# A change to a kernel

A Trainium2 kernel in raw Bass. Each change is traced through the code before it is run; then its result is given, and at the end why.

## The inputs

From the reference program:

~~~python
D_MODEL = 1024
BATCH = 1
SEQ = 256
DEPTH = 1
GRID_W = 64
CTX_LEN = 256
HEAD_DIM = 128
N_Q_HEADS = 8
N_KV_HEADS = 2
Q_PER_KV = N_Q_HEADS // N_KV_HEADS
Q_BLOCK = 128
ROPE_THETA = 10000.0
GLA_HEADS = 4
GLA_DK = D_MODEL // (2 * GLA_HEADS)
GLA_DV = D_MODEL // GLA_HEADS
GLA_GATE_RANK = 16
GLA_GATE_NORM = 16.0
GLA_CHUNK = 64
D_FF = 4 * D_MODEL
EPS = 1e-6
IN_SIZES = (
    N_KV_HEADS * HEAD_DIM,
    N_KV_HEADS * HEAD_DIM,
    GLA_HEADS * GLA_DK,
    GLA_HEADS * GLA_DV,
    GLA_GATE_RANK,
    GLA_GATE_RANK,
    N_Q_HEADS * HEAD_DIM,
    GLA_HEADS * GLA_DK,
    GLA_HEADS * GLA_DV,
    D_MODEL,
    D_MODEL,
)
N_CTX_GROUPS = 6
D_IN = int(sum(IN_SIZES))
IN_OFFSETS = tuple(int(o) for o in np.cumsum(IN_SIZES)[:-1])
CTX_COLS = int(sum(IN_SIZES[:N_CTX_GROUPS]))
N_MIXERS = 2
MLSTM_HEADS = 4
MLSTM_DK = 128
MLSTM_DV = D_MODEL // MLSTM_HEADS
MLSTM_CHUNK = 128
QK_WIDTH = MLSTM_HEADS * MLSTM_DK
V_WIDTH = MLSTM_HEADS * MLSTM_DV
PLE_DIM = 256
def setup_inputs(seed=0):
    out = dict(first_inputs(seed))
    for name, value in second_inputs(seed + 1).items():
        if name != "x":
            out[name + "_2"] = value
    return out
def setup_inputs(seed=0):
    import zlib
    import numpy as np
    out = dict(_drawn_inputs(seed))
    spreads = {}
    factors = {'norm1': 8.0,
     'q_norm': 39.29,
     'k_norm': 37.984,
     'b_gk_fwd': 8.0,
     'w_gk_bwd': 2.804,
     'b_gk_bwd': 8.0,
     'gla_norm': 22.524,
     'norm2': 17.589,
     'norm_ple_2': 200.0,
     'ple_gate_b_2': 200.0,
     'norm_mix_2': 44.96,
     'norm_mlp_2': 8.0,
     'mlstm_head_norm_2': 64.0,
     'p_2': 8.0,
     'mlstm_b_gates_2': 4.643,
     'ple_w_2': 8.0,
     'ple_gate_w_2': 8.0}
    for name, (base, spread) in spreads.items():
        noise = np.random.default_rng([zlib.crc32(name.encode()), seed]).standard_normal(out[name].shape)
        drawn = base * np.exp(spread * noise) if base else spread * noise
        out[name] = jnp.asarray(drawn.astype(out[name].dtype))
    for name, factor in factors.items():
        out[name] = (out[name] * factor).astype(out[name].dtype)
    return out
~~~

## The kernel

This version passes the check below. Parts that the changes do not touch are left out, as marked.

~~~python
from contextlib import ExitStack
import concourse.bass as bass
from concourse import mybir
import numpy as np
F32 = mybir.dt.float32
F32R = mybir.dt.float32r
U8 = mybir.dt.uint8
I32 = mybir.dt.int32
NO_SIGN = 0x7FFFFFFF
ALU = mybir.AluOpType
ACT = mybir.ActivationFunctionType
AX = mybir.AxisListType.X
P = 128
# ... lines 14 to 16 left out
TT = T // P
NC = 512
RAW = 4
EPS = 1e-6
# ... lines 21 to 25 left out
QK_SCALE = float(HD) ** -0.5
GATE_NORM = 16.0
# ... lines 28 to 33 left out
MIXER1 = ["gk", "gq", "kv", "gv0", "gv1", "aq0", "aq1", "ga0", "go0", "go1", "ga1", "wba0", "wba1", "gg0", "gg1",
          "wbg0", "wbg1", "wo0", "wo1"]
# ... lines 36 to 75 left out
class Plan:
# ... lines 77 to 84 left out
    def woven(self, n, side=(), ada=None):
        parts = [(g, q) for g in range(len(group_kinds(n))) for q in range(pieces(n, g))]
        rounds, cuts, sums = (((0, 3, 6, 9), (1, 4, 7, 10), ()) if len(parts) == 16 else
                              ((0, 2, 3, 5), (1, 3, 4, 6), ()) if ada is None else
                              ((0, 1, 2, 3), (1, 2, 3, 4), (4, 5, 6, 7)))
        after = SPLIT[SPLIT_AT[n] + 1]
        done = 0
        for i, (g, q) in enumerate(parts):
            self.steps.append(("mm", n, g, q))
            if i in rounds:
                self.steps.append(("round", after, rounds.index(i)))
            upto = (i + 1) * len(side) // len(parts)
            for s in side[done:upto]:
                self.steps += s if isinstance(s, list) else [s] if s else []
            done = upto
            if i in cuts:
                self.steps.append(("cut", after, cuts.index(i)))
            if i in sums:
                self.steps.append(("ada", ada, sums.index(i)))
            if q == pieces(n, g) - 1:
                self.steps.append(("evac", n, g))
                if g == 0:
                    for m in self.sums:
                        self.steps += [("mm", m, 0, 0), ("evac", m, 0)]
                    self.sums = []
        if ada is not None:
            self.sums = [f"ada{ada}"]
# ... lines 112 to 160 left out
def mixer1_plan():
# ... lines 162 to 168 left out
                ("turn", "n1", (2, 3)), ("mm", "gq", 0, 2), ("mm", "gq", 0, 3), ("evac", "gq", 0)])
    p.steps += p.group("gk", 2) + [("evac", "gk", 2), ("prepare",), ("mm", "gk", 3, 0), ("ada", 6, 0), ("mm", "gk", 3, 1),
                                   ("ada", 6, 1), ("mm", "gk", 3, 2), ("ada", 6, 2), ("mm", "gk", 3, 3), ("evac", "gk", 3),
                                   ("ada", 6, 3)]
    p.steps += [("mm", "lr", 0, 0), ("round", "kv", 0), ("cut", "kv", 0), ("evac", "lr", 0), ("round", "kv", 1),
                ("cut", "kv", 1), ("mm", "gq", 1, 0), ("gate", 0), ("round", "kv", 2), ("mm", "gq", 1, 1), ("log_decay", 0),
                ("cut", "kv", 2), ("round", "kv", 3), ("mm", "gq", 1, 2), ("cut", "kv", 3), ("mm", "gq", 1, 3),
                ("evac", "gq", 1)]
    p.sums = ["ada6"]
    lv, att = level_steps(), [("att", i) for i in range(N_ATT + 3)]
    parts = len(lv) / 7
    a, b, c = (round(parts * i) for i in (2, 4, 6))
    p.woven("kv", lv[:a])
    p.woven("gv0", lv[a:b])
    p.woven("gv1", lv[b:c])
    k, q = ([("rope", x, i) for i in range(5)] for x in "kq")
    p.woven("aq0", lv[c:] + [k[0], k[1]])
    gs = [("gstate", j) for j in range(6)]
    p.woven("aq1", [gs[0], k[2], gs[1], k[3], gs[2], k[4], gs[3], q[0]])
    p.woven("ga0", [gs[4], q[1], gs[5], None, q[2], ("qkturn", 0), q[3]])
    p.woven("go0", [None, att[0], ("qkturn", 1), att[1], None] + att[2:6], ada=7)
    p.woven("go1", att[6:14], ada=8)
    out = out_steps()
    p.woven("ga1", att[14:] + [("gosilu",), ("sigmoid", "ga0"), ("explog",), ("gomul",)], ada=9)
    p.woven("wba0", out[:9], ada=4)
    p.woven("wba1", [("sigmoid", "ga1"), ("explog",)] + out[9:18], ada=5)
    p.woven("gg0", out[18:] + [("merge", "gla", h, 5) for h in range(2)])
    p.woven("gg1", [("merge", "gla", h, 5) for h in range(2, 4)] + [("sigmoid", "gg0")], ada=10)
    p.sums = []
    p.steps += [("sigmoid", "gg1"), ("explog",)]
# ... lines 199 to 205 stand in the diff
def mixer2_plan():
    last = lambda j, t: ("last", "a", j, t)
    p = Plan([("round", "mq", 0), ("cut", "mq", 0), ("round", "mq", 1), ("cut", "mq", 1), ("round", "mq", 2),
              ("round", "mq", 3), last(0, 0), last(0, 1), last(1, 0), ("turn", "n3", (0, 1)), ("added", "a", 1, 0),
              last(1, 1), ("cut", "mq", 2)])
    a, b, c, d = ([("mhead", x, h) for h in range(GH)] for x in "abcd")
    sq = [("msq", h) for h in range(GH)]
    m = [{i: ("merge", "mix", h, i) for i in range(2, 6)} for h in range(GH)]
    gates = lambda i: ("mgates", i)
    p.steps += [("mm", "mq", 0, 0), ("mm", "mq", 0, 1), ("turn", "n3", (2, 3)), ("cut", "mq", 3), ("round", "mk", 0), ("mm", "mq", 1, 0),
                ("mm", "mq", 1, 1), ("norm", "n3"), ("round", "mk", 1), ("cut", "mk", 0), ("mm", "mq", 0, 2),
                ("cut", "mk", 1), ("mm", "mq", 0, 3), ("evac", "mq", 0), gates(0), ("mm", "mq", 1, 2), ("round", "mk", 2),
                ("cut", "mk", 2), ("round", "mk", 3), ("cut", "mk", 3), gates("t"), ("mm", "mq", 1, 3), ("evac", "mq", 1)]
    p.woven("mk", [None, gates(1), None, gates(2), None, None, None, gates(3)])
    p.woven("mv0", [None, a[0], None, None, b[0], a[1], None, None])
    p.woven("mo0", [c[0], [d[0], b[1]], None, sq[0], a[2], c[1], d[1], sq[1]])
    p.woven("mv1", [b[2], ("mnorm", 0), ("sigmoid", "mo0"), ("explog",), m[0][2], a[3], m[0][3], m[1][2], m[0][4],
                    m[1][3], m[1][4]])
    p.woven("mo1", [m[0][5], c[2], d[2], b[3], sq[2], c[3], d[3], m[1][5], sq[3]])
    o, e = "wmo0", "wmo1"
    half = lambda i: [("round", e, i), ("cut", e, i)]
    p.steps += [("mm", o, 0, 0), ("mnorm", 1), half(0)[0], ("mm", o, 1, 0), ("sigmoid", "mo1"), half(0)[1],
                ("explog",), m[2][2], m[3][2], half(1)[0], ("mm", o, 0, 1), ("mm", o, 1, 1), half(1)[1],
                ("mm", e, 0, 0), m[2][3], m[2][4], ("mm", e, 1, 0), m[3][3], m[3][4], m[2][5], ("mm", e, 0, 1), m[3][5],
                ("mm", e, 1, 1)]
    p.steps += half(2) + half(3)
    p.steps += [("mm", o, 0, 2), ("mm", o, 0, 3), ("evac", o, 0), ("mm", o, 1, 2), ("mm", o, 1, 3), ("evac", o, 1),
                ("round", "bu0", 0), ("cut", "bu0", 0), ("round", "bu0", 1), ("mm", e, 0, 2), ("mm", e, 0, 3),
                ("evac", e, 0), ("turn", "n4", (0, 1)), ("cut", "bu0", 1), ("mm", e, 1, 2), ("mm", e, 1, 3), ("evac", e, 1)]
    return p.steps
# ... lines 236 to 249 left out
DVE_READS = ("wba0", "wba1", "wbg0", "wbg1", "wo0", "wo1", "wmo0", "wmo1", "pg0", "pg1", "ada6", "ada7",
# ... lines 251 to 253 left out
    _e = "dve" if _k[0] in DVE_READS else "act"
    EVAC[_k] = (_e, 1 + sum(e == _e for e, _ in EVAC.values()))
ADA_ORDER = [s[1] for s in PLAN1 if s[0] == "ada" and s[2] == 0] + [11]
CUTS1 = [("pw", s[1]) if s[0] == "pcut" else (s[1] if s[0] == "cut" else f"ada{s[1]}", s[2])
         for s in PLAN1 if s[0] in ("cut", "ada", "pcut")]
CUTS = list(CUTS1)
for _n in SPLIT[SPLIT_AT["au1"]:]:
    CUTS += [("ada11", j) for j in range(4) if _n == "ad7"] + [(_n, j) for j in range(UNITS_OF[_n])]
UNIT = {u: i for i, u in enumerate(CUTS)}
UNIT_AT = {n: UNIT[n, 0] for n, j in CUTS}
N_UNITS = len(CUTS)
TURNS = ["n0", "n1", "n2", "n3", "n4", "n5"]
TURN_AT = {n: i for i, n in enumerate(TURNS)}
SHIFTED = ("n0", "n1", "n2")
BLOCKS = [(n, b) for n in ("n0", "n1") for b in range(4)]
BLOCKS += [(n, b) for n in TURNS[2:] for b in range(4)]
BLOCK_AT = {k: i for i, k in enumerate(BLOCKS)}
Y_AT, _y = {}, [0, 0]
for _n, _b in BLOCKS:
    _e = 1 if _n in SHIFTED and _b % 2 else 0
    _y[_e] += 1
    Y_AT[_n, _b] = (_e, _y[_e])
HEADS_OF = {x: [f"{x}{h}" for h in range(GH)] for x in ("gla", "mix")}
STAT_AT = {n: i for i, n in enumerate(["n0", "n1", "k", "q"] + HEADS_OF["gla"] + ["n2", "n3", "mix0", "mix1"]
                                      + ["n4", "n5"])}
MERGED = {"gla": 0, "mix": GH}
SIGMOIDS = ["ga0", "ga1", "gg0", "gg1", "mo0", "mo1"]
SQ_AT = {n: i for i, n in enumerate(["n0", "n1", "n2", "n3", "n4", "n5"])}
RES_AT = {"n2": 0, "n3": 4, "n4": 8, "n5": 12, "out": 16}
PIECES = [(t, j) for j in range(2) for t in range(TT)]
OUT_PIECES = [(t, j) for t in range(TT) for j in range(2)]
# ... lines 285 to 290 stand in the diff
N_FIRST, N_PARAMS = 3, 9
def build(nc, a, out):
    with ExitStack() as ctx:
        def sb(name, shape, dt=F32):
            return ctx.enter_context(nc.sbuf_tensor(name, shape, dt))
        def sem(name):
            return ctx.enter_context(nc.semaphore(name))
        raw = sb("raw", [P, RAW, 2, NC])
        w_hi = sb("w_hi", [P, 2, 8, NC], F32R)
        w_lo = sb("w_lo", [P, 2, 8, NC], F32R)
        act_hi = sb("act_hi", [P, KC, 2 * T], F32R)
        act_lo = sb("act_lo", [P, KC, 2 * T], F32R)
        small_hi = sb("small_hi", [P, 512], F32R)
        small_lo = sb("small_lo", [P, 768], F32R)
        pick = sb("pick", [P, 16])
        pick_r = sb("pick_r", [P, GH], F32R)
        small = sb("small", [P, 512])
        res = sb("res", [P, TT, D])
        arena = sb("arena", [P, 16, 1024])
        rows = sb("rows", [P, 2, D])
        cols = sb("cols", [P, N_COLS])
        mods = sb("mods", [P, 48, 2])
        gains = sb("gains", [P, 3, KC])
        rope = sb("rope", [P, TT, 2, HD])
        consts = sb("consts", [P, 6, P])
        lvl_mask = sb("lvl_mask", [P, N_LVL - 1, P], U8)
        stat = sb("stat", [P, 8, 16])
        mg = sb("mg", [P, 10, 16])
        gate_row = sb("gate_row", [P, 16])
        silu_c = sb("silu_c", [P, KC, 2])
# ... lines 321 to 433 left out
        group_done = sem("group_done")
        evac_act, evac_dve = sem("evac_act"), sem("evac_dve")
        dve_chain, act_chain = sem("dve_chain"), sem("act_chain")
        silu_sig, silu_ready, mods_ready = sem("silu_sig"), sem("silu_ready"), sem("mods_ready")
        row_out, row_turned = sem("row_out"), sem("row_turned")
        ada_sum_done = sem("ada_sum_done")
        gain_ready = sem("gain_ready")
        sq_act, var_ready, guess_ready = sem("sq_act"), sem("var_ready"), sem("guess_ready")
        norm_ready = sem("norm_ready")
        turned, turn_y_dve, turn_y_act, turn_hi, turn_done = (
            sem("turned"), sem("turn_y_dve"), sem("turn_y_act"), sem("turn_hi"), sem("turn_done"))
        roped, qkt_done, qkt_act, qkt_dve = (sem(n) for n in ("roped", "qkt_done", "qkt_act", "qkt_dve"))
        q_sq = sem("q_sq")
        score_done, nmax_ready, exp_done, prob_ready = (
            sem("score_done"), sem("nmax_ready"), sem("exp_done"), sem("prob_ready"))
        pt_done, pt_evac, ot_done, ot_hi, ot_lo = (
            sem("pt_done"), sem("pt_evac"), sem("ot_done"), sem("ot_hi"), sem("ot_lo"))
        go_sig, gomul_done, sig_ready = sem("go_sig"), sem("gomul_done"), sem("sig_ready")
        gs_mm, gs_ln, gs_g, gs_cum, gs_exp, gs_kd, gs_out, gs_copy = (
            sem(n) for n in ("gs_mm", "gs_ln", "gs_g", "gs_cum", "gs_exp", "gs_kd", "gs_out", "gs_copy"))
        gx_mm, gx_ln, gx_g, gx_scan, gx_eq, gx_qin = (
            sem(n) for n in ("gx_mm", "gx_ln", "gx_g", "gx_scan", "gx_eq", "gx_qin"))
        lv_arg, lv_exp, lv_z, lv_mm, lv_put = (sem(n) for n in ("lv_arg", "lv_exp", "lv_z", "lv_mm", "lv_put"))
        gout_done, gout_evac = sem("gout_done"), sem("gout_evac")
        head_sq, head_ready, head_turned, head_y, head_hi, head_lo = (
            sem(n) for n in ("head_sq", "head_ready", "head_turned", "head_y", "head_hi", "head_lo"))
        y_ready, y_turned, y_hi, y_lo = sem("y_ready"), sem("y_turned"), sem("y_hi"), sem("y_lo")
        res_ready = sem("res_ready")
        hid_done, relu_done, hsq_done, hhi_done, hlo_done = (
            sem(n) for n in ("hid_done", "relu_done", "hsq_done", "hhi_done", "hlo_done"))
# ... lines 464 to 469 stand in the diff
                             "mg_mt", "mg_md", "mg_em"))
        pick_ready, mg_hi, mg_lo, mh_bc, mh_arg, mh_exp, mh_s, mh_sd, mh_num, mh_out = (
            sem(n) for n in ("pick_ready", "mg_hi", "mg_lo", "mh_bc", "mh_arg", "mh_exp", "mh_s", "mh_sd", "mh_num", "mh_out"))
        pg_sig = sem("pg_sig")
        out_dve, out_act, stored = sem("out_dve"), sem("out_act"), sem("stored")
        sq_out, out_scale, x_gained = sem("sq_out"), sem("out_scale"), sem("x_gained")
        block = ctx.enter_context(nc.Block())
        def wait_cut(eng, u):
            eng.wait_ge(unit_cut, u + 1)
        def wait_block(eng, name, b):
            e, count = Y_AT[name, b]
            eng.wait_ge(turn_y_act if e else turn_y_dve, count)
        def gain_shift(name):
            return {"n0": (gains[:, 0], mods[:, 0:KC, 0]), "n1": (gains[:, 1], mods[:, 0:KC, 1]),
                    "n2": (gains[:, 2], mods[:, 24:32, 0])}[name]
        def wait_landed(eng, round_, slot):
            eng.wait_ge(raw_in[slot], 16 * round_ + 16)
        def wait_used(eng, n):
            if n[1] == "u":
                eng.wait_ge(hid_done, UP0[n[0]] + 2 * int(n[2:]) + 2)
            elif n[1] == "d":
                eng.wait_ge(down_done, (FF_STEPS - 1) * "ab".index(n[0]) + int(n[2:]) + 1)
            else:
                last = len(group_kinds(n)) - 1
                eng.wait_ge(group_done, GROUP_AT[n, last] + 1)
        @block.sync
        def _(sp):
            stream = a["stream"]
            for p in range(EARLY_UNITS):
                if p >= 9:
                    sp.wait_ge(strips_done, p - 8)
                sp.dma_start(early_unit(p), a["early"][p]).then_inc(ada_in[p], 16)
                if p == 7:
                    for u in (0, 1):
                        sp.dma_start(raw[:, u], stream[u]).then_inc(raw_in[u], 16)
            for u in (2, 3):
                sp.wait_ge(strips_done, u + 6)
                sp.dma_start(raw[:, u], stream[u]).then_inc(raw_in[u], 16)
            sp.dma_start(ctx_in, a["ctx"].rearrange("a (t p) n -> p (a t) n", p=P)).then_inc(ctx_loaded, 16)
            first = RAW
            rounds = (N_UNITS - first) // RAW
            with sp.Fori(0, rounds) as i:
                for s in range(RAW):
                    wait_cut(sp, RAW * i + (first - RAW + s))
                    sp.dma_start(raw[:, s], stream[RAW * i + (first + s)]).then_inc(raw_in[s], 16)
            for u in range(first + rounds * RAW, N_UNITS):
                wait_cut(sp, u - RAW)
                sp.dma_start(raw[:, u % RAW], stream[u]).then_inc(raw_in[u % RAW], 16)
            for t in range(TT):
                sp.wait_ge(out_dve, t + 1)
                sp.dma_start(out[0, t * P:(t + 1) * P, 0:NC], x_out[:, t, 0:NC]).then_inc(stored, 16)
            sp.wait_ge(stored, 32 * TT)
        @block.gpsimd
        def _(pool):
            def cuts(tiles):
                for n in tiles:
                    if CUTS[UNIT_AT[n] - 1][0] not in POOL_CUTS:
                        wait_cut(pool, UNIT_AT[n] - 1)
                    for j in range(UNITS_OF[n]):
                        u, at = UNIT_AT[n] + j, slice(2 * j, 2 * j + 2)
# ... lines 530 to 535 stand in the diff
            for target, name in ((small[:, 0:384], "small"), (wgk, "wgk"), (rope[:, :, :, :], "rope"),
                                 (mask_in, "lvl_mask"), (lr_x[4 * RANK:4 * RANK + 1, :], "ones_row")):
                pool.dma_start(target, a[name]).then_inc(params_in, 16)
            for target, name in ((qk_row[:, 0, :], "q_norm"), (qk_row[:, 1, :], "k_norm"), (gate_row[:, :], "b_gates")):
                pool.dma_start(target, a[name].partition_broadcast(P)).then_inc(params_in, 16)
            pool.wait_ge(ot_done, N_ATT)
            for r in range(4):
                pool.dma_start(b_rows[32 * r:32 * r + 1, :], a["b_rows"][r:r + 1, :]).then_inc(b_rows_in, 16)
# ... lines 544 to 549 stand in the diff
            pool.dma_start(fin_row, a["norm_final"].partition_broadcast(P)).then_inc(late_in, 16)
            pool.dma_start(bias_row, a["ple_b"].partition_broadcast(P)).then_inc(late_in, 16)
            pool.wait_ge(late_in, 32)
            pool.wait_ge(res_ready, RES_AT["out"] + 2)
            pool.tensor_tensor(x_out[:, 0, NC:D], res[:, 0, NC:D], fin_row[:, NC:D], ALU.mult).then_inc(x_gained, 1)
        @block.tensor
        def _(pe):
            def product(o, w, x, x_cols, n_cols, start, stop, feature_major=False, shared=False):
                wh, wl = w[0][:, n_cols], w[1][:, n_cols]
                xh, xl = x[0][:, x_cols], x[1][:, x_cols]
                pairs = ((xl, wh), (xh, wh), (xh, wl))
                for m, (xs, ws) in enumerate(pairs):
                    left, right = (ws, xs) if feature_major else (xs, ws)
                    last = pe.matmul(o, left, right, start=start and m == 0, stop=stop and m == 2,
                                     skip_group_check=shared)
                return last
            def keep_awake(bank, n, columns=NC):
                moving = consts[:, 0:4, :].rearrange("p m n -> p (m n)")[:, 0:columns]
                for _ in range(n):
                    pe.matmul(bank[:, 0:columns], ident, moving, start=True, stop=True)
            def chunk(n, k):
                ts = SPLIT_AT[n] % 2
                return (w_hi[:, ts, k], w_lo[:, ts, k])
            def acts(k):
                return (act_hi[:, k], act_lo[:, k])
            def ada_fin(o, tile):
                pe.wait_ge(ada_sum_done, ADA_ORDER.index(tile) + 1)
                return pe.matmul(o[:, :], ones, ada_sum, start=True, stop=True)
            def mm(n, g, q):
                kind, which = group_kinds(n)[g]
# ... lines 580 to 625 left out
                elif kind == "a":
                    for k in (2 * q, 2 * q + 1):
                        if g == 0 and k % 2 == 0:
                            wait_chunks(k)
                        if n == "wo0" and k % 4 == 0:
# ... lines 631 to 655 left out
            def turn(name, quarters=range(4)):
                i = TURN_AT[name]
                source = res if name in SCALED_LATER else x_norm2 if name == "n2" else x_norm
                if name == "n3" and quarters[0] == 0:
                    pe.wait_ge(relu_done, UP0["b"])
                for b in quarters:
# ... lines 662 to 667 left out
                    elif b < TT or name == "n2":
# ... lines 669 to 944 left out
            def m_head(part, h):
                if part == "a":
# ... lines 947 to 957 left out
                    head = pick_r[0:GH, h:h + 1].broadcast_to([GH, P])
# ... lines 959 to 1020 left out
            for step in PLAN1 + [("mlp", "a")] + PLAN2 + [("mlp", "b")] + PLAN3:
# ... lines 1022 to 1048 left out
                elif kind == "mlp":
                    mlp(step[1], {"a": "n2", "b": "n4"}[step[1]])
# ... lines 1051 to 1055 left out
        def _(act):
# ... lines 1057 to 1077 left out
            def evac(n, g):
# ... lines 1079 to 1091 left out
                scale = 1.0
# ... lines 1093 to 1100 left out
                elif n in ("gk", "gq", "mq", "mk"):
                    o = {"gk": gk_x, "gq": gq_x, "mq": mq_t, "mk": mk_t}[n][:, 2 * which:2 * which + 2, :]
                    i = pair_view
                    scale = QK_SCALE if n == "gq" else 1.0
                elif n in ("gv0", "gv1"):
                    if (n, g) == ("gv0", 0):
                        act.wait_ge(masks_ready, 1)
                    o = gv[:, which, int(n[2]) * NC:(int(n[2]) + 1) * NC]
                elif n == "kv":
                    o = kv[:, which, :]
                elif n in ("ga0", "ga1", "gg0", "gg1"):
                    if n == "gg0" and which == 0:
                        act.wait_ge(gomul_done, 1)
                    if n == "ga0" and which == 0:
                        act.wait_ge(gs_kd, GH)
                    o = gate_of(n)[:, which, :]
                elif n == "pw":
                    t, j = which
                    o = pw_out[:, t, j * NC:(j + 1) * NC]
                else:
                    target = {"aq": q_in, "go": go_x, "mo": mo}.get(n[:2])
                    if n[0] == "m":
                        act.wait_ge(mr_ready, 1)
                        scale = stat[:, 2, which:which + 1]
                    if n[:2] == "mv":
                        h = 2 * int(n[2])
                        o, i = mv[:, which, h:h + 2, 0:DV], bank[:, :].rearrange("p (h e) -> p h e", h=2)
                    else:
                        o = target[:, which, int(n[2]) * NC:(int(n[2]) + 1) * NC]
                act.activation(o, i, ACT.Copy, scale=scale).then_inc(evac_act, 1)
            def square_sum(name, source):
                i = SQ_AT[name]
                if i > 0:
                    act.wait_ge(var_ready, STAT_AT[name])
                for n, (t, j) in enumerate(PIECES):
# ... lines 1136 to 1146 stand in the diff
                act.activation(stat[:, 6, s], stat[:, 3, s], ACT.Exp, scale=-0.5).then_inc(guess_ready, 1)
            def square_out(i):
                t, j = OUT_PIECES[i]
                if i == 0:
                    act.wait_ge(var_ready, STAT_AT["n5"] + 1)
                for p, (lo, hi) in enumerate(OUT_HALVES[i]):
                    act.wait_ge(res_ready, RES_AT["out"] + i + p + 1)
                    c = 2 * t + j + p
                    act.activation(junk[:, i % 2 * NC + lo:i % 2 * NC + hi], res[:, t, j * NC + lo:j * NC + hi],
                                   ACT.Square, accum_out=stat[:, 4, c:c + 1]).then_inc(sq_out, 1)
            def rows_out(t):
                act.wait_ge(out_scale, t + 1)
                if t == 0:
                    act.wait_ge(x_gained, 1)
                act.activation(x_out[:, t, NC:D], x_out[:, t, NC:D], ACT.Copy,
                               scale=stat[:, 6, t:t + 1]).then_inc(out_act, 1)
                act.wait_ge(out_act, t + 1)
                act.dma_start(out[0, t * P:(t + 1) * P, NC:D], x_out[:, t, NC:D]).then_inc(stored, 16)
            def turn(name, quarters=range(4)):
                i, y = TURN_AT[name], turn_y
                half = T if name == "n1" else 0
                for b in quarters:
                    if name in SHIFTED and b % 2 == 0:
                        gain, shift = gain_shift(name)
                        act.wait_ge(turned, 4 * i + b + 2)
                        if name == "n1":
                            act.wait_ge(turn_done, BLOCK_AT["n0", b + 1] + 1)
                        act.wait_ge(gain_ready, {"n0": 1, "n1": 2, "n2": 5}[name] + (b if name != "n2" else 0))
                        for k in range(4):
                            at = 4 * (b // TT) + k
                            ins = act.activation(y[:, b + 1, k], psum[5 + b][:, k * P:(k + 1) * P], ACT.Identity,
                                                 scale=gain[:, at:at + 1], bias=shift[:, at:at + 1])
# ... lines 1179 to 1182 left out
            def attention(i):
# ... lines 1184 to 1194 left out
                if i < N_ATT:
# ... lines 1196 to 1199 left out
                    act.activation(prob[:, i % 3, :], psum[4 + i % 2][:, :], ACT.Exp, bias=stat[:, 0, i:i + 1],
                                   scale=q_scale[:, 0, at:at + 1], accum_out=stat[:, 1, i:i + 1]).then_inc(exp_done, 1)
            def log1p_exp(o, i, done, n):
                chain(act.activation(o, i, ACT.Abs))
                chain(act.activation(o, o, ACT.Exp, scale=-1.0))
                act.activation(o, o, ACT.Ln, bias=1.0).then_inc(done, 1)
            def gla_state(j):
# ... lines 1207 to 1212 left out
                if 0 <= h < GH:
# ... lines 1214 to 1216 left out
                    act.activation(gs_b.rearrange("p t d n -> p (t d n)"), psum[5][:, :], ACT.Exp,
                                   scale=1.0 / GATE_NORM).then_inc(gs_exp, 1)
# ... lines 1219 to 1227 left out
            def gla_keep(h):
                act.wait_ge(lv_arg, (h + 1) * N_LVL)
                act.activation(gx_b[h % 2], gx_b[h % 2], ACT.Exp, scale=1.0 / GATE_NORM).then_inc(gx_eq, 1)
            def gla_level(s):
                n = s + 1
                if n < N_ITEMS and n % PER_HEAD > 0:
# ... lines 1234 to 1237 left out
                    for m in range(2):
                        ins = act.activation(gx_z[k % 3][:, m].rearrange("p (n h t) -> p n h t", h=2, t=LEVELS[k % N_LVL]),
                                             crossed(gx_d[k % 2], m, LEVELS[k % N_LVL]), ACT.Exp,
                                             scale=(2 * m - 1) / GATE_NORM)
                    ins.then_inc(lv_exp, 1)
            def gla_out(h):
# ... lines 1244 to 1248 left out
                if h >= 1:
                    act.wait_ge(var_ready, STAT_AT[f"gla{h}"])
                for t in range(TT):
                    b = psum[7][:, t * DV:(t + 1) * DV]
                    ins = act.activation(b, b, ACT.Square, accum_out=stat[:, 4, t:t + 1])
# ... lines 1254 to 1266 left out
            def head_squares(h):
                act.wait_ge(mh_out, h + 1)
                if h == 0:
                    act.wait_ge(var_ready, STAT_AT["mix0"])
                for t in range(TT):
                    ins = act.activation(slots(10)[:, t * DV:(t + 1) * DV], head_of("mix", h)[:, t, :], ACT.Square,
                                         accum_out=stat[:, 4, 2 * h + t:2 * h + t + 1])
# ... lines 1274 to 1287 left out
            def hidden(tag, i, c):
# ... lines 1289 to 1294 left out
                for g in range(2):
# ... lines 1296 to 1298 left out
                    act.activation(act_hi[:, 4 * c + 2 * g:4 * c + 2 * g + 2, T:2 * T],
                                   hid_r[:, g].rearrange("p (b t) -> p b t", b=2), ACT.Square).then_inc(hhi_done, 1)
# ... lines 1301 to 1332 left out
            def m_gates(part):
# ... lines 1334 to 1339 left out
                elif part == 3:
# ... lines 1341 to 1343 left out
                    act.activation(mg[:, 9, :], mg[:, 8, :], ACT.Exp, scale=-1.0).then_inc(mg_em, 1)
            def m_head(part, h):
                if part == "a":
                    act.wait_ge(mh_arg, h + 1)
                    act.activation(m_d, m_d, ACT.Exp, scale=-1.0).then_inc(mh_exp, 1)
# ... lines 1349 to 1353 left out
            for step in PLAN1 + [("mlp", "a")] + PLAN2 + [("mlp", "b")] + PLAN3:
# ... lines 1355 to 1383 left out
                elif kind == "pcut":
# ... lines 1385 to 1394 left out
                elif kind == "rope":
                    if step[1] == "q" and step[2] % 2 == 0:
# ... lines 1397 to 1400 left out
                        for t in range(TT):
                            half = slice(j * NC, (j + 1) * NC)
                            act.activation(slots(14 + t)[:, half], q_in[:, t, half], ACT.Square).then_inc(q_sq, 1)
# ... lines 1404 to 1441 left out
                elif kind == "mlp":
                    mlp(step[1], {"a": "n2", "b": "n4"}[step[1]])
# ... lines 1444 to 1452 left out
        def _(dve):
# ... lines 1454 to 1472 left out
            def ada(tile, j):
# ... lines 1474 to 1478 left out
                for k in range(2):
# ... lines 1480 to 1483 left out
                    if j > 0 and k == 0:
                        wait_cut(dve, UNIT[n, j - 1])
                    ins = dve.scalar_tensor_tensor(out=ada_sum, in0=w, scalar=c, in1=ada_sum, op0=ALU.mult,
                                                   op1=ALU.add)
                    if k == 0:
                        chain(ins)
                    else:
                        ins.then_inc(unit_cut, 1)
                if j == 3:
                    wait_cut(dve, u)
                    if tile in GT_TILES:
                        r = 32 * GT_TILES.index(tile)
                        dve.wait_ge(b_rows_in, 64)
                        dve.tensor_tensor(ada_sum[r:r + 1, :], ada_sum[r:r + 1, :], b_rows[r:r + 1, :],
                                          ALU.add).then_inc(ada_sum_done, 1)
                    else:
                        dve.tensor_copy(stat[:, 7, 15:16], ada_sum[:, 0:1]).then_inc(ada_sum_done, 1)
            def rstd_start(n, width, at=0):
                dve.tensor_scalar(stat[:, 5, at:at + n], stat[:, 4, at:at + n], 1.0 / width, EPS, ALU.mult,
                                  ALU.add).then_inc(var_ready, 1)
            def rstd_finish(name, n, at=0):
                v, y, w = (stat[:, r, at:at + n] for r in (5, 6, 7))
                dve.wait_ge(guess_ready, STAT_AT[name] + 1)
                chain(dve.tensor_tensor(w, y, y, ALU.mult))
                chain(dve.tensor_tensor(w, w, v, ALU.mult))
                chain(dve.tensor_scalar(w, w, -0.5, 1.5, ALU.mult, ALU.add))
                chain(dve.tensor_tensor(y, y, w, ALU.mult))
            def rstd(name, n, width, at=0):
                rstd_start(n, width, at)
                rstd_finish(name, n, at)
# ... lines 1514 to 1519 stand in the diff
                if name == "n1":
                    dve.wait_ge(turned, 4)
                    dve.wait_ge(ctx_loaded, 16)
                norm_sums(name, source)
                if name in SCALED_LATER:
                    return
                if name == "n2":
                    for b in range(TT):
                        norm_quarter(b)
                    return
                for t in range(TT):
                    dve.tensor_scalar(x_norm[:, t, :], source[:, t, :], stat[:, 6, t:t + 1], None,
                                      ALU.mult).then_inc(norm_ready, 1)
            def norm_quarter(b):
                t, half = b % TT, slice(b // TT * NC, (b // TT + 1) * NC)
                dve.tensor_scalar(x_norm2[:, t, half], res[:, t, half], stat[:, 6, t:t + 1], None,
                                  ALU.mult).then_inc(norm_ready, 1)
            def turn(name, quarters=range(4)):
                i, y = TURN_AT[name], turn_y
                half = T if name == "n1" else 0
                if name in SHIFTED:
                    gain, shift = gain_shift(name)
                else:
                    at = {"n3": C_MIX, "n4": C_MLP, "n5": C_PLE}[name]
                    gain = cols[:, at:at + KC]
                def lo(b):
                    dve.wait_ge(turn_hi, BLOCK_AT[name, b] + 1)
                    c = half + (b % TT) * P
                    s = slice(4 * (b // TT), 4 * (b // TT) + 4)
                    lo_part(act_lo[:, s, c:c + P], y[:, b], act_hi[:, s, c:c + P]).then_inc(turn_done, 1)
                for b in quarters:
# ... lines 1551 to 1555 left out
                    if name in SHIFTED:
                        for k in range(4):
                            at = 4 * (b // TT) + k
                            ins = dve.tensor_scalar(y[:, b, k], psum[4 + b][:, k * P:(k + 1) * P], gain[:, at:at + 1],
                                                    shift[:, at:at + 1], ALU.mult, ALU.add)
                    else:
                        s = slice(4 * (b // TT), 4 * (b // TT) + 4)
                        src = psum[4 + b][:, :].rearrange("p (k t) -> p k t", k=4)
                        ins = dve.tensor_tensor(y[:, b], src, gain[:, s].unsqueeze(2).broadcast_to([P, 4, P]), ALU.mult)
# ... lines 1565 to 1567 left out
                    if name == "n2" and b == 0:
# ... lines 1569 to 1579 left out
            def evac(n, g):
# ... lines 1581 to 1587 left out
                if kind == "fin":
                    c, s = 4 * int(n[3:]), stat[:, 7, 0:4]
                    chain(dve.tensor_reduce(s, bank[:, :].rearrange("p (b k) -> p b k", b=4), AX, ALU.add))
                    dve.tensor_tensor(mods[:, c:c + 4, 0], s, cols[:, C_ADA + c:C_ADA + c + 4],
                                      ALU.add).then_inc(evac_dve, 1)
# ... lines 1593 to 1596 left out
                elif n[:3] == "wbg":
# ... lines 1598 to 1604 left out
                    dve.tensor_tensor(y, y, ga_half[j][:, which, :], ALU.add).then_inc(y_ready, 1)
# ... lines 1606 to 1611 left out
                elif n[:3] == "wmo":
                    half = slice(int(n[3]) * NC, (int(n[3]) + 1) * NC)
                    dve.tensor_tensor(res[:, which, half], res[:, which, half], bank[:, :],
                                      ALU.add).then_inc(evac_dve, 1)
                    dve.wait_ge(evac_dve, count)
                    dve.tensor_copy(stat[:, 7, 14:15], res[:, which, half][:, 0:1]).then_inc(res_ready, 1)
                else:
# ... lines 1619 to 1623 left out
                    for lo, hi in OUT_HALVES[i]:
                        dve.scalar_tensor_tensor(out=e_[:, lo:hi], in0=bank[:, lo:hi], scalar=stat[:, 6, which:which + 1],
                                                 in1=bias_row[:, j * NC + lo:j * NC + hi], op0=ALU.mult,
                                                 op1=ALU.add).then_inc(evac_dve, 1)
# ... lines 1628 to 1636 left out
            def add_res(t, half, x):
                dve.tensor_tensor(res[:, t, half], res[:, t, half], x, ALU.add).then_inc(res_ready, 1)
            def rope_keys(part):
# ... lines 1640 to 1643 left out
                g = qk_row[:, 1, :].unsqueeze(1).broadcast_to([P, KVH, HD])
                if part < 2:
                    for t in (2 * part, 2 * part + 1):
                        chain(dve.tensor_tensor(a_, heads[t], heads[t], ALU.mult))
                        chain(dve.tensor_reduce(stat[:, 4, t * KVH:(t + 1) * KVH], a_, AX, ALU.add))
# ... lines 1649 to 1653 left out
                for t in ((0,), (1,), (2, 3))[part - 2]:
                    x = heads[t]
                    r = stat[:, 6, t * KVH:(t + 1) * KVH].unsqueeze(2).broadcast_to([P, KVH, HD])
# ... lines 1657 to 1661 left out
                    cos = rope[:, t, 0, :].unsqueeze(1).broadcast_to([P, KVH, HD])
# ... lines 1663 to 1665 left out
                    for s in range(2):
                        w = sin[:, :, s, :].unsqueeze(1).broadcast_to([P, KVH, 2, HD // 4])
                        ins = dve.tensor_tensor(swap(b_)[:, :, :, s, :], swap(x)[:, :, :, 1 - s, :], w, ALU.mult)
                    chain(ins)
                    ins = dve.tensor_tensor(x, a_, b_, ALU.add)
# ... lines 1671 to 1674 left out
            def rope_queries(part):
# ... lines 1676 to 1679 left out
                if part % 2 == 0:
                    if j == 0:
                        gain = qk_row[:, 0, :].rearrange("p (x s f) -> p x s f", x=2, s=2)
                        ins = dve.tensor_tensor(rope[:, :, 0, :], rope[:, :, 0, :],
                                                qk_row[:, 0, :].unsqueeze(1).broadcast_to([P, TT, HD]), ALU.mult)
# ... lines 1685 to 1688 left out
                    for t in range(TT):
                        dve.wait_ge(q_sq, 2 * j + t + 1)
                        c = t * QH + j * (QH // 2)
                        ins = dve.tensor_reduce(stat[:, 4, c:c + QH // 2], split(slots(14 + t)[:, half]), AX, ALU.add)
# ... lines 1693 to 1697 left out
                for t in range(TT):
                    x = split(q_in[:, t, half])
                    a_, b_ = (split(slots(i)[:, half]) for i in (14, 15))
                    cos = rope[:, t, 0, :].unsqueeze(1).broadcast_to([P, QH // 2, HD])
                    sin = rope[:, t, 1, :].rearrange("p (x s f) -> p x s f", x=2, s=2)
                    dve.tensor_tensor(a_, x, cos, ALU.mult)
                    for s in range(2):
                        w = sin[:, :, s, :].unsqueeze(1).broadcast_to([P, QH // 2, 2, HD // 4])
                        ins = dve.tensor_tensor(halves(b_)[:, :, :, s, :], halves(x)[:, :, :, 1 - s, :], w, ALU.mult)
                    chain(ins)
                    ins = dve.tensor_tensor(x, a_, b_, ALU.add)
# ... lines 1709 to 1733 left out
            def gla_state(j):
                h = j - 1
                if 0 <= h < GH:
                    dve.wait_ge(gs_exp, h + 1)
                    keys = gk_ctx[:, :, h * HD:(h + 1) * HD].unsqueeze(2).broadcast_to([P, 2, 2, HD])
# ... lines 1739 to 1750 left out
            def gla_decay(h):
                dve.wait_ge(gx_g, h + 1)
                b = gx_b[h % 2]
                dve.tensor_tensor_scan(b[:, 0, :], gx_l[:, 0, :], gx_l[:, 0, :], 0.0, ALU.add, ALU.bypass)
                dve.tensor_tensor_scan(b[:, 1, ::-1], gx_l[:, 1, ::-1], gx_l[:, 1, ::-1], 0.0, ALU.add,
# ... lines 1756 to 1763 left out
            def gla_level(s):
                n = s - 3
                if 0 <= n < N_ITEMS:
# ... lines 1767 to 1772 left out
                    if e == 0:
                        dve.scalar_tensor_tensor(out=to[:, 0:2, :], in0=blocks, scalar=2.0,
                                                 in1=ident.unsqueeze(1).broadcast_to([P, 2, P]), op0=ALU.mult,
# ... lines 1776 to 1778 left out
                    else:
                        dve.wait_ge(lv_put, n)
                        mask = lvl_mask[:, e - 2, :].unsqueeze(1).broadcast_to([P, 2, P])
# ... lines 1782 to 1801 left out
            def merge(name, h, part):
# ... lines 1803 to 1821 left out
                elif part == 4:
                    dve.wait_ge(head_turned, n + 1)
                    first = {"gla": C_GLA, "mix": C_HEAD}[name] + 2 * h
                    gain = cols[:, first:first + 2].unsqueeze(1).unsqueeze(3).broadcast_to([P, TT, 2, P])
# ... lines 1826 to 1851 left out
            def mlp(tag, name):
                if tag == "a":
                    dve.scalar_tensor_tensor(out=gains[:, 2], in0=mods[:, 32:40, 0], scalar=1.0,
                                             in1=cols[:, C_N2:C_N2 + KC], op0=ALU.add, op1=ALU.mult).then_inc(gain_ready, 1)
# ... lines 1856 to 1882 left out
            def last_down(tag, j, t):
# ... lines 1884 to 1889 left out
                else:
                    dve.scalar_tensor_tensor(out=res[:, t, half], in0=psum[2 * t + j][:, :],
                                             scalar=stat[:, 2, t:t + 1], in1=res[:, t, half], op0=ALU.mult,
                                             op1=ALU.add).then_inc(res_ready, 1)
            def final_scale(t):
# ... lines 1895 to 1901 left out
                if len(OUT_HALVES[i]) > 1:
                    chain(dve.tensor_scalar(v, a_, b_, c_, ALU.add, ALU.add))
                else:
                    chain(dve.tensor_tensor(v, a_, b_, ALU.add))
                chain(dve.tensor_scalar(v, v, -0.5 / D, -0.5 * EPS, ALU.mult, ALU.add))
                chain(dve.tensor_scalar(y.bitcast(I32), v.bitcast(I32), -0.5, float(ROOT_BITS), ALU.mult, ALU.add))
                for n in range(3):
                    chain(dve.tensor_scalar(w, y, y, v, ALU.mult, ALU.mult))
                    ins = dve.scalar_tensor_tensor(out=y, in0=w, scalar=1.5, in1=y, op0=ALU.add, op1=ALU.mult)
# ... lines 1911 to 1922 left out
            def m_gates(part):
                if part == "t":
                    dve.wait_ge(mg_mm, 2)
                    dve.wait_ge(mr_ready, 1)
                    for t in range(TT):
                        ins = dve.scalar_tensor_tensor(out=mg_g[:, t], in0=psum[5][:, 16 * t:16 * t + 16],
                                                       scalar=stat[:, 2, t:t + 1], in1=gate_row[:, :], op0=ALU.mult,
                                                       op1=ALU.add)
# ... lines 1931 to 1947 left out
                elif part == 3:
# ... lines 1949 to 1951 left out
                    chain(dve.tensor_tensor(mg[:, 8, :], psum[7][:, 0:16], mg[:, 6, :], ALU.add))
                    dve.tensor_scalar(mg[:, 8, :], mg[:, 8, :], LOWEST, None, ALU.max).then_inc(mg_md, 1)
            def m_head(part, h):
# ... lines 1955 to 1967 left out
                elif part == "b":
                    dve.wait_ge(mh_exp, h + 1)
                    diag = m_d.rearrange("p j (b c) -> p j b c", c=P)[:, :, 0:3:2, :]
                    chain(dve.tensor_tensor(diag, diag, tri_pair.unsqueeze(1).broadcast_to([P, 2, 2, P]), ALU.mult))
# ... lines 1972 to 1978 left out
                elif part == "d":
# ... lines 1980 to 1996 left out
                    for t, lo, hi, bank, c in spans(1):
                        o = m_h[:, t, h * DV + lo:h * DV + hi]
                        ins = dve.scalar_tensor_tensor(out=o, in0=bank[:, c:c + hi - lo],
                                                       scalar=stat[:, 0, 2 * t + 1:2 * t + 2], in1=o, op0=ALU.mult,
                                                       op1=ALU.add)
                    ins.then_inc(mh_out, 1)
            for step in PLAN1 + [("mlp", "a")] + PLAN2 + [("mlp", "b")] + PLAN3:
# ... lines 2004 to 2022 left out
                elif kind == "prepare":
# ... lines 2024 to 2028 left out
                    dve.tensor_tensor(pick[0:32, :], ident[0:32, 0:16], ident[0:32, 16:32], ALU.add).then_inc(pick_ready, 1)
# ... lines 2030 to 2032 left out
                elif kind == "mods":
# ... lines 2034 to 2040 left out
                    dve.tensor_tensor(mods[:, 0:16, :].rearrange("p (a c) v -> p a c v", a=2)[:, :, at, :], sums,
                                      bias.unsqueeze(3).broadcast_to([P, 2, 4, 2]), ALU.add).then_inc(mods_ready, 1)
                    dve.wait_ge(mods_ready, half + 1)
                    for v in range(2):
                        dve.scalar_tensor_tensor(out=gains[:, v, at], in0=mods[:, KC + 4 * half:KC + 4 * half + 4, v],
                                                 scalar=1.0, in1=cols[:, C_N1 + 4 * half:C_N1 + 4 * half + 4],
                                                 op0=ALU.add, op1=ALU.mult).then_inc(gain_ready, 1)
# ... lines 2048 to 2051 left out
                elif kind == "pcut":
# ... lines 2053 to 2094 left out
                elif kind == "mlp":
                    mlp(step[1], {"a": "n2", "b": "n4"}[step[1]])
# ... lines 2097 to 2179 left out
~~~

## The check

Each version is built for the chip and then run in the instruction-level simulator with its race detector on. The run must end, and the outputs must be finite and agree with the reference within bounds. A version can fail by a data race, a semaphore race, a deadlock, NaN or inf, wrong values, a read of memory that it has not written, or a refusal by the build. The simulator fills memory that was never written with NaN and refuses most reads of bytes that still belong to an earlier tile.

## Change 1, to the kernel above

~~~diff
--- before.py
+++ after.py
@@ -199,7 +199,7 @@
     y = [("yturn", i) for i in range(4)]
     p.woven("wbg0", [None] * 6 + [y[0]] + [None])
     p.woven("wbg1", [("pload",), y[1]] + [None] * 3 + [y[2]] + [None] * 2)
-    p.woven("wo0", [None, y[3], ("pcut", 0)] + [None] * 5)
+    p.woven("wo0", [None, None, [("pcut", 0), y[3]]] + [None] * 5)
     p.woven("wo1", [None, ("pcut", 1)] + [None] * 6)
     p.steps += [("mm", "pw", g, 0) for g in range(3)]
     return p.steps
@@ -285,6 +285,7 @@
 OUT_HALVES = [(0, NC)], [(0, NC)], [(0, NC)], [(0, NC // 2), (NC // 2, NC)]
 ROOT_BITS = 0x1EF759DF
 QK_BLOCKS = (tuple(zip(range(4), (7, 6, 4, 5))), ((4, 7), (5, 6)))
+ROOT_ON_POOL = ("n2",)
 SCALED_LATER = ("n3", "n4", "n5")
 AWAKE = {}
 UP0 = {"a": 0, "b": 2 * FF_STEPS}
@@ -464,6 +465,7 @@
         down_done, acc_done = sem("down_done"), sem("acc_done")
         gt_done, gt_ready = sem("gt_done"), sem("gt_ready")
         mr_ready, me_ready = sem("mr_ready"), sem("me_ready")
+        root_set = sem("root_set")
         ones_set = sem("ones_set")
         mg_mm, mg_rows, mg_raw, mg_ln, mg_ls, mg_cum, mg_ud, mg_ut, mg_max, mg_mt, mg_md, mg_em = (
             sem(n) for n in ("mg_mm", "mg_rows", "mg_raw", "mg_ln", "mg_ls", "mg_cum", "mg_ud", "mg_ut", "mg_max",
@@ -530,6 +532,8 @@
                         pool.wait_ge(hi_done, SUNIT_AT[n] + j + 1)
                         pool.tensor_tensor(w_lo[:, SPLIT_AT[n] % 2, at], raw[:, u % RAW],
                                            w_hi[:, SPLIT_AT[n] % 2, at].bitcast(F32), ALU.subtract).then_inc(unit_cut, 1)
+            root = stat[:, 7, 12:13]
+            pool.memset(root, -0.5).then_inc(root_set, 1)
             wait_cut(pool, UNIT_AT["gk"] + 3)
             pool.wait_ge(strips_done, EARLY_UNITS)
             pool.dma_start(consts[:, 1:6], a["consts"][:, 1:6]).then_inc(params_in, 16)
@@ -544,6 +548,11 @@
             pool.wait_ge(gout_done, GH)
             pool.dma_start(res[:, :, :], a["x"].rearrange("a (t p) n -> p (a t) n", p=P)).then_inc(x_again, 16)
             pool.dma_start(p_in, a["p_t"]).then_inc(p_loaded, 16)
+            pool.wait_ge(root_set, 1)
+            for name in ROOT_ON_POOL:
+                pool.wait_ge(var_ready, STAT_AT[name] + 1)
+                pool.tensor_tensor(stat[:, 6, 0:TT], stat[:, 5, 0:TT], root.broadcast_to([P, TT]),
+                                   ALU.pow).then_inc(guess_ready, 1)
             cuts(POOL_CUTS)
             pool.wait_ge(res_ready, RES_AT["n4"] + 4)
             pool.wait_ge(hid_done, UP0["b"] + 6)
@@ -1136,11 +1145,14 @@
                     if name in RES_AT:
                         act.wait_ge(res_ready, RES_AT[name] + n + 1)
                     ins = act.activation(junk[:, n % 2 * NC:(n % 2 + 1) * NC], source[:, t, j * NC:(j + 1) * NC],
-                                         ACT.Square, accum_out=stat[:, 4, 2 * t + j:2 * t + j + 1])
+                                         ACT.Square, scale=1.0 / 32.0 if name in ROOT_ON_POOL else 1.0,
+                                         accum_out=stat[:, 4, 2 * t + j:2 * t + j + 1])
                     if n == 1:
                         chain(ins)
                 ins.then_inc(sq_act, 1)
             def guess(name, n, at=0):
+                if name in ROOT_ON_POOL:
+                    return
                 s = slice(at, at + n)
                 act.wait_ge(var_ready, STAT_AT[name] + 1)
                 chain(act.activation(stat[:, 3, s], stat[:, 5, s], ACT.Ln))
@@ -1514,6 +1526,11 @@
             def norm_sums(name, source):
                 dve.wait_ge(sq_act, SQ_AT[name] + 1)
                 pairs = stat[:, 4, 0:4].rearrange("p (t j) -> p t j", t=TT)
+                if name in ROOT_ON_POOL:
+                    dve.scalar_tensor_tensor(out=stat[:, 5, 0:TT], in0=pairs[:, :, 0], scalar=EPS, in1=pairs[:, :, 1],
+                                             op0=ALU.add, op1=ALU.add).then_inc(var_ready, 1)
+                    dve.wait_ge(guess_ready, STAT_AT[name] + 1)
+                    return
                 chain(dve.tensor_tensor(stat[:, 4, 0:TT], pairs[:, :, 0], pairs[:, :, 1], ALU.add))
                 rstd(name, TT, D)
             def norm(name, source):
~~~

### Trace

1. The diff, hunk by hunk.
- Plan: in `wo0`, `y[3]` moves from side slot 1 to slot 2, behind `("pcut", 0)`. The list keeps 8 entries.
- `ROOT_ON_POOL = ("n2",)` and semaphore `root_set` are new.
- Pool: memset of `stat[:, 7, 12:13]` to -0.5 at the very start, incrementing `root_set`.
- Pool: after the `p_in` load, waits on `root_set` and `var_ready`, then a `pow` from `stat[:, 5, 0:2]` and the root into `stat[:, 6, 0:2]`, incrementing `guess_ready`.
- ACT: the n2 squares get scale 1/32; `guess` returns at once for n2.
- DVE: `norm_sums` for n2 writes `stat[:, 5, 0:2]` in one instruction, waits on `guess_ready` and returns.

2. The plan. `wo0` has 8 parts and 8 side entries, so `upto = i + 1` and side[i] follows mm i. At i=1 `y[3]` used to run before mm 2, which is (g=0, q=2), k=4,5. Now the order is mm 2, round, `pcut` 0, `y[3]`. Does mm 2 wait for the turn that now follows it on the same queue? The four turns follow the `wbg` evacuations: y[0] after `wbg0` g=0, y[1] after its g=1, y[2] after `wbg1` g=0, y[3] after `wbg1` g=1. So y[3] carries row tile 1, half 1, while mm 2 multiplies row tile 0 and needs y[2]. The first use of y[3] would be (g=1, q=2), at i=6. The wait under `if n == "wo0" and k % 4 == 0:` is left out. Its condition has no `g == 0`, unlike the one above it, which fits a count that depends on the row tile. No cycle is shown, but the count itself is unseen.

3. Does the swap alter `CUTS`? `pcut` 0 still falls in i=2, after `round` 1 and before the cut at i=3. The stream order and unit indices are unchanged. Whether `pcut` 0 writes a buffer that y[3] uses cannot be seen, as both bodies are left out.

4. Arithmetic for n2. ACT Square with scale 1/32 gives x²/1024, and D is 1024. The two halves sum as (a + EPS) + b, which is the mean square plus EPS. That equals the old `1.0 / width, EPS` result. With exponent -0.5 the power is the reciprocal root, and the omitted Newton step is not needed for an accurate pow.

5. Counts. `var_ready` still rises once for n2, to STAT_AT["n2"]+1. `guess_ready` also rises once, now from Pool. Can ACT's increment for n3 be confused with it? DVE does not raise `var_ready` for n3 until it has passed its n2 wait on `guess_ready`, and ACT's guess for n3 waits on that count. Pool's n2 increment likewise follows a `var_ready` raised after gla3 finished. The two engines' increments are ordered.

6. `stat[:, 6, 0:2]` and `stat[:, 5, 0:2]`. Earlier DVE users precede the DVE instruction that raises `var_ready`, and ACT's earlier work precedes `sq_act`. Pool writes row 6 after that, and `norm_quarter` reads it after `guess_ready`. Ordered.

7. Pool's own queue. It waits for n2 before `cuts(POOL_CUTS)`. If some Pool cut were needed by n2 there would be a cycle. The tuple is left out; the wait following the cuts concerns `RES_AT["n4"] + 4`, so the cuts look like MLP tiles after n2. Operands of the pow are all in SBUF, as GpSimd requires, and fp32; the Trainium skill does not say whether `pow` is accepted there.

8. Who else writes the bytes of root, `stat[:, 7, 12:13]`? Visible writers of row 7: `ada` column 15; the `wmo` evacuation column 14 (later); `fin` columns 0:4; and `rstd_finish`, where `v, y, w = (stat[:, r, at:at + n] for r in (5, 6, 7))` makes w a scratch in row 7 of width n.

9. How wide does n get? Norms use TT=2 and keys TT*KVH=4. Queries: `c = t * QH + j * (QH // 2)` with QH=8. j=0 fills columns 0:4 and 8:12; j=1 fills 4:8 and 12:16. STAT_AT has a single entry "q", and one `var_ready` count per entry, so the query root is taken once, over all 16 columns. ACT's attention uses `q_scale` only at the exp, which allows that single late root. The call is in the left-out lines 1709 to 1733, but the only shape consistent with one count is n=16, at=0. Then w is `stat[:, 7, 0:16]`, which covers column 12.

10. When? The last query squares (part 2) run in `ga0`, long before n2. Order of DVE's write to column 12 against Pool's memset: the memset raises `root_set`, and the only wait on it is Pool's own, placed after `ot_done` and `gout_done`. Between the memset and the query step Pool issues only waits and DMAs. A DMA's completion, such as `params_in`, vouches for its own data and not for the memset: completion is what the instruction's semaphore gives, and the Trainium skill's GPSIMD Engine Reference states that a following Pool instruction is not a barrier for the previous one across cores. The kernel itself waits on `root_set` even on Pool. So nothing orders the memset with DVE's `dve.tensor_tensor(w, y, y, ALU.mult)` on column 12: two writes, a race to a detector that goes by semaphores.

11. What value arrives, if no race is reported? After the Newton step w = -0.5·v·y² + 1.5, about 1.0. Pool's pow then computes v^1.0, the variance itself, instead of its reciprocal root. n2 is scaled by a wrong finite factor, and the MLP branch goes wrong. Pool's read of column 12 is itself ordered behind DVE's write by `var_ready`.

12. Weighing. The root constant lies in scratch that the query statistics appear to overwrite. The unordered writes are met first, at the query root; wrong values would follow if the detector took Pool's DMA order as covering the memset. The unseen lines 1709 to 1733 leave some room for a narrower query scratch, in which case everything else printed closes. The forecast is a data race on `stat[:, 7, 12:13]`, with wrong values as the runner-up.

Verdict before the run: it fails with a data race (chance of passing: 27 in 100).

### Result

The version failed with a data race.

~~~text
RaceCondition: Single-core race (core 0)
WRITE(stat) without proper synchronization with prior op WRITE(stat) which is Pool instruction #5, but this WRITE is only synchronized with Pool instructions through #4.
Prior Instruction I-140 :  PL Memset out=[dt.float32@stat_set+124:[[128, 128], [1, 1]]] mode=Const constant=3204448256  update:S[root_set]++1
Current Instruction I-6551 : DVE TensorTensor wait:S[guess_ready]>=4 out=[dt.float32@stat_set+112:[[128, 128], [1, 16]]] in=[dt.float32@stat_set+96:[[128, 128], [1, 16]], dt.float32@stat_set+96:[[128, 128], [1, 16]]] op=AluOpType.mult  update:S[dve_chain]++1
~~~

## Trying a fix

Steps 9 and 10 found it: `stat_set+124` is row 7, column 12, the early memset; `stat_set+112` with 16 elements is the query root's `w`, and `guess_ready>=4` is `STAT_AT["q"] + 1`. The memset must follow that scratch use, behind the n2 `var_ready`.

~~~diff
--- before.py
+++ after.py
@@ -534,5 +534,4 @@
                                            w_hi[:, SPLIT_AT[n] % 2, at].bitcast(F32), ALU.subtract).then_inc(unit_cut, 1)
             root = stat[:, 7, 12:13]
-            pool.memset(root, -0.5).then_inc(root_set, 1)
             wait_cut(pool, UNIT_AT["gk"] + 3)
             pool.wait_ge(strips_done, EARLY_UNITS)
@@ -549,4 +548,6 @@
             pool.dma_start(res[:, :, :], a["x"].rearrange("a (t p) n -> p (a t) n", p=P)).then_inc(x_again, 16)
             pool.dma_start(p_in, a["p_t"]).then_inc(p_loaded, 16)
+            pool.wait_ge(var_ready, STAT_AT[ROOT_ON_POOL[0]] + 1)
+            pool.memset(root, -0.5).then_inc(root_set, 1)
             pool.wait_ge(root_set, 1)
             for name in ROOT_ON_POOL:
~~~

The query root's accesses are chained on DVE before n2 raises `var_ready`, so the memset now follows them, and -0.5 survives until the pow. DVE waits for `guess_ready` before any later scratch use. No space or semaphore count changes. The remaining risks were hidden by the early stop: the wait of `wo0` on the moved `y[3]`, the Pool cuts behind n2, and the accuracy of the pow. They look likely to hold. Chance of passing: 80 in 100.

The patched version passed the check.

The run confirms that the patch cures the fault: -0.5 is written after the query scratch is finished with, and the outputs agree, though the patched version was not run on a chip. "must follow that scratch use, behind the n2 `var_ready`" is too strict: by the order in `STAT_AT`, `var_ready` at `STAT_AT["q"] + 2` would likely do, though the call of the query root and the body of `chain` are left out and this wait was not run. The patch gives up setting the constant early.

## Why change 1 failed

The deciding rule is the message's: a write must be synchronized with another engine's prior write to the same bytes. Before the change Pool wrote nothing in `stat`, so the printed DVE scratch needed no order against it. A chip would be harmed too: by the code, even if the early memset lands first, `w` ends near 1.0, so the `pow` would give about the variance instead of its reciprocal root (not run).

The trace in hindsight. The forecast was right. Steps 8 to 10 decided it, and the message confirms the width that step 9 inferred from a single "q" entry without lines 1709 to 1733.

Step 9 is false on "keys TT*KVH=4": `rope_keys` takes t in `(2 * part, 2 * part + 1)` for parts 0 and 1, so four tiles of KVH=2, 8 columns. Column 12 still lies outside them.

Steps 2, 3 and 7 rested on left-out lines. The pass of the patched version, which keeps those hunks, shows no fault in the moved turn or in the place of `POOL_CUTS`, and shows that the build and the simulator accept Pool's `pow`; a chip's acceptance stays open. Step 11's second fault was not run; in the patched version the memset comes after the query root, so it cannot arise there.

To carry over. When a change parks a long-lived constant in a shared statistics buffer, take every slice that any helper uses in that row, with its offset and at its widest, and see whether one covers the constant. If one does, check that every other access to those bytes is ordered with the constant's write, and that none overwrites the constant before its last read.
